# A change to a kernel

A Trainium2 kernel in raw Bass. Each change is traced through the code before it is run; then its result is given, and at the end why.

## The inputs

From the reference program:

~~~python
D_MODEL = 2048
BATCH = 1
SEQ = 256
DEPTH = 1
DEC_BATCH = 8
DEC_SEQ = 4
PAST_LEN = 256
PAGE_SIZE = 128
GDN_HEADS = 8
GDN_DK = 128
GDN_DV = 128
GDN_CONV = 4
GDN_CHUNK = 64
GDN_QK_W = GDN_HEADS * GDN_DK
GDN_V_W = GDN_HEADS * GDN_DV
DSA_HEADS = 8
DSA_KV_HEADS = 2
DSA_HEAD_DIM = 128
IDX_HEADS = 8
IDX_DIM = 64
IDX_SCALE = IDX_HEADS ** -0.5 * IDX_DIM ** -0.5
DSA_TOPK = 256
Q_BLOCK = 128
ROPE_THETA = 500000.0
ROPE_FRACTION = 4
D_FF = 5632
FFN_CONV = 3
NORM_EPS = 1e-6
kernel_name = "hybrid_gdn_dsa_convffn_decode_step"
~~~

The reference program's inputs, by name, type and shape:

~~~text
x_prompt: float32 [1, 256, 2048]
x_sample: float32 [8, 4, 2048]
c_prompt: float32 [1, 2048]
c_sample: float32 [8, 2048]
cache_k: float32 [1, 20, 128, 2, 128]
cache_v: float32 [1, 20, 128, 2, 128]
cache_idx_k: float32 [1, 20, 128, 64]
page_table: int32 [8, 2]
state_gdn: float32 [1, 8, 8, 128, 128]
state_gdn_conv: float32 [1, 8, 3, 3072]
state_ffn_conv: float32 [1, 8, 2, 11264]
w_ada: float32 [1, 2048, 12288]
b_ada: float32 [1, 12288]
g_norm1: float32 [1, 2048]
w_in: float32 [1, 2048, 10328]
w_gdn_conv: float32 [1, 4, 3072]
a_log: float32 [1, 8]
dt_bias: float32 [1, 8]
g_gdn_norm: float32 [1, 128]
w_gdn_out: float32 [1, 1024, 2048]
w_dsa_out: float32 [1, 1024, 2048]
w_o: float32 [1, 2048, 2048]
g_norm2: float32 [1, 2048]
w_up: float32 [1, 2048, 11264]
w_ffn_conv: float32 [1, 3, 11264]
b_ffn_conv: float32 [1, 11264]
w_down: float32 [1, 5632, 2048]
g_final: float32 [2048]
~~~

## The kernel

This version passes the check below. Parts that the changes do not touch are left out, as marked.

~~~python
from contextlib import ExitStack
import numpy as np
import concourse.bass as bass
from concourse import mybir
P = 128
D_MODEL, SEQ, DB, TS = 2048, 256, 8, 4
PAGE, PAST, NPOOL = 128, 256, 20
H, DK, CONV = 8, 128, 4
QH, KV, HD = 8, 2, 128
IH, ID = 8, 64
D_FF, FCONV = 5632, 3
ROPE_THETA, EPS = 500000.0, 1e-6
NS = DB * TS
N = SEQ + NS
NC = 1 + DB
NCP = NC + NC % 2
# ... lines 17 to 21 left out
QKV_T, Z_T, DSA_T = 3 * H, H, 16
# ... lines 23 to 26 left out
LV = 7
L_S = PAST + TS
TOPK_P, TOPK_S = min(256, SEQ // 4), min(256, L_S // 4)
IDX_SCALE = IH ** -0.5 * ID ** -0.5
NEG_MASK, NEG_TAKEN, BIG = -2.0e38, -3.0e38, 1.0e30
# ... lines 32 to 42 left out
PHASES = [("ada1", 2 * KT // CT * (KT // KS)), ("small", KT // KS), ("dsa", DSA_T // CT * (KT // KS)), ("z", Z_T // CT * (KT // KS)),
# ... lines 44 to 58 left out
UNITS = KV + QH
# ... lines 60 to 64 left out
def in_slot(j):
    n, s = divmod(j, KT // KS)
    if N_DSA <= n < N_Z:
        return BASE["dsa"] + D_ORDER[n - N_DSA] * (KT // KS) + s
# ... lines 69 to 78 left out
TB = 4
# ... lines 80 to 82 left out
TURN_COL = 4 * P - CT * TB * NCP
# ... lines 84 to 94 left out
    total, at, gaps = sum(w[k] for k in FILL), 0, [[] for _ in range(NPOS)]
# ... lines 96 to 104 left out
def mix_slot(j):
    kind, i = KIND[j]
    if kind == "A":
        return BASE["ada2"] + TB * (KT // KS) * (i // KT) + i % KT // KS
# ... lines 109 to 133 left out
def constants():
    f = np.float32
    c = {}
    c["ident"] = np.eye(P, dtype=f)
    c["ones"] = np.ones((P, P), f)
    j, i = np.meshgrid(np.arange(P), np.arange(P), indexing="ij")
    c["neg"] = np.where(i >= j, 0.0, -BIG).astype(f)
    c["lev"] = np.stack([((i >> (l + 1)) == (j >> (l + 1))) & (((i >> l) & 1) == 1) & (((j >> l) & 1) == 0)
                         for l in range(LV)], 1).astype(f)
    hj, js, hi_, is_ = j // NS, j % NS, i // NS, i % NS
    same = (hj == hi_) & (js % DB == is_ % DB)
    tj, ti = js // DB, is_ // DB
# ... lines 146 to 154 stand in the diff
    rot_m = np.zeros((P, 2, P), f)
    for n, d in enumerate((HD, ID)):
        rot = d // 4
        half = rot // 2
        inv = (f(ROPE_THETA) ** (-np.arange(half, dtype=f) * f(2.0 / rot))).astype(f)
        ang = (pos[None, :] * inv[:, None]).astype(f)
        cos, sin = np.cos(ang).astype(f), np.sin(ang).astype(f)
# ... lines 162 to 164 left out
            tab[o:o + half, 2 * n + 1] = tab[o + half:o + rot, 2 * n + 1] = sin
            for a in range(half):
                rot_m[o + half + a, n, o + a] = -1.0
                rot_m[o + a, n, o + half + a] = 1.0
    c["rope"], c["rotm"] = tab, rot_m
# ... lines 170 to 189 stand in the diff
DEAD = ("rope", "rotm", "causal", "causal_s")
def decoder_step(nc, A, O):
    f32, f32r, i32 = mybir.dt.float32, mybir.dt.float32r, mybir.dt.int32
    ALU, ACT, AX = mybir.AluOpType, mybir.ActivationFunctionType, mybir.AxisListType
    ds = bass.ds
    ctx = ExitStack()
    with ctx:
        base0 = ((nc.sbuf_base + 31) // 32) * 32
        class Place:
            def __init__(self, at):
                self.at = at
            def take(self, name, shape, dt=f32):
                size = 4 * int(np.prod(shape[1:]))
                t = nc.alloc_sbuf_tensor_at(name, shape, dt, offset=self.at)
                self.at += (size + 31) // 32 * 32
                return t
        fixed = Place(base0)
        consts_at = fixed.at
        consts = fixed.take("consts", [P, sum(CONST_SIZE.values())])
        cv, off = {}, 0
        for name, size in CONST_SIZE.items():
            if name == DEAD[0]:
                dead_at = (consts_at + 4 * off + 31) // 32 * 32
                dead_end = consts_at + 4 * (off + sum(CONST_SIZE[d] for d in DEAD))
            cv[name] = consts[:, off:off + size]
            off += size
# ... lines 216 to 222 stand in the diff
        causal_s, sel, eps_c, one_c = cv["causal_s"], cv["sel"], cv["eps"], cv["one"]
        vec = fixed.take("vec", [P, V_ALL])
        ada = fixed.take("ada", [P, 6 * KT, NC])
        c_f = fixed.take("c_f", [P, KT, NCP])
        ptab = fixed.take("ptab", [1, DB * (PAST // PAGE)], i32)
# ... lines 228 to 262 left out
        dsa = pl.take("dsa", [P, DSA_T, N])
        small_at = pl.at
        ikk = pl.take("ikk", [P, N])
        sm_iw = pl.take("sm_iw", [H, N])
# ... lines 267 to 269 left out
        ip = Place(in_at)
        ccx = ip.take("ccx", [P, QKV_T, NS])
        ctmp = ip.take("ctmp", [P, QKV_T, DB])
        wk_s = Place(ip.at).take("wk_s", [P, L_S])
        wsel = Place(ip.at + 4 * 272).take("wsel", [P, 2, P])
        ctl = ip.take("ctl", [P, QKV_T, HI_S])
        cpt = ip.take("cpt", [P, QKV_T, CONV - 1])
        ik_c = Place(ip.at).take("ik_c", [P, DB // 2, L_S])
        cy = ip.take("cy", [P, 2, CT, N])
        rt = ip.take("rt", [P, CT, N])
        bias_p = ip.take("bias_p", [P, P + SEQ])
        bias_s = ip.take("bias_s", [P, L_S])
        s_p = ip.take("s_p", [P, P + SEQ])
        s_s = ip.take("s_s", [P, L_S])
        p_t = ip.take("p_t", [P, 3, P])
        stat = ip.take("stat", [P, 4, 3])
        vtok = ip.take("vtok", [P, 2, KV * HD])
        vtok_s = ip.take("vtok_s", [P, KV * HD])
        pn = ip.take("pn", [P, NS])
        pn_t = ip.take("pn_t", [P, P])
        o_n = ip.take("o_n", [P, 2, P])
# ... lines 291 to 307 stand in the diff
        sm_b = zp.take("sm_b", [H, N])
        sm_t = zp.take("sm_t", [H, 2, N])
        rel = zp.take("rel", [P, 4, SEQ])
# ... lines 311 to 317 stand in the diff
        hs = Place(ht_at).take("hs", [P, KT, NS])
        np_.at += 4 * HB * N
        hf = np_.take("hf", [P, HB, SEQ])
        amul = np_.take("amul", [P, KT, NC])
        gp = Place(ring_at + 2 * 4 * KS * CT * P)
# ... lines 323 to 331 left out
        sqs = sq_.take("sqs", [P, 2 * H, NS])
# ... lines 333 to 335 left out
        rows_q = Place(gq.at).take("rows_q", [H, 4, H, NS])
# ... lines 337 to 387 left out
        hcx = fh.take("hcx", [P, 2 * FT, NS])
        htmp = Place(ht_at).take("htmp", [P, 2 * FT, DB])
        for q_ in (pl, gq, tp, fh):
            assert q_.at <= nc.sbuf_usable_end, (q_.at, nc.sbuf_usable_end)
        bank = [ctx.enter_context(nc.psum_tensor(f"bank{i}", [P, 512], f32)) for i in range(8)]
# ... lines 393 to 415 left out
        G = {n: sem("gdn_" + n) for n in (
            "pe rq tr sq ssq ln rowm e dec kend nv t bt xs us s1c r1 o rs on ot og oh ol spout").split()}
        Q = {n: sem("quad_" + n) for n in "pe kqv e dec nv t bt xs ksc r us o rs on up og oh ol".split()}
        sin, sout = [sem("quad_sin0"), sem("quad_sin1")], [sem("quad_sout0"), sem("quad_sout1")]
        g_steps = ["bc", "kt", "vt"] + [f"{n}{l}" for l in range(LV) for n in ("x", "dt")] + ["u0", "s1", "ks", "u1", "s2"]
# ... lines 421 to 424 left out
        X = {n: sem("dsa_" + n) for n in (
            "load raw rot rotd v l8 iwt iwd sw idx rel acc iqm sidx srel ssc newk ikl kvl vt vtd clr qm "
# ... lines 427 to 490 left out
        def _(sp):
# ... lines 492 to 498 left out
            def load_four(r, use, at, k):
                sp.wait_ge(raw_free[r], use + 1)
                sp.dma_start(raw_m[r], A["stream"][ds(at, TB, step=KT // KS), :, k * CT * P:(k + 1) * CT * P].rearrange("s p n -> p s n")).then_inc(raw_in[r], 16)
# ... lines 502 to 509 left out
            def gather_kv(k):
# ... lines 511 to 513 left out
                sp.dma_start(v_c[:, b, g, :],
                              A["cv"][ds(pid, 1), :, :].rearrange("s p n -> (s p) n")).then_inc(X["kvl"], 16)
# ... lines 516 to 597 left out
        def _(act):
# ... lines 599 to 773 left out
            for n in range(1, N_IN + 1):
# ... lines 775 to 779 left out
                elif n - 1 < N_QKV or n == N_IN:
                    if n - 1 == N_Z:
                        act.wait_ge(X["acc"], 2 * IH)
# ... lines 783 to 789 left out
                if n == 2:
                    act.wait_ge(X["iwt"], 1)
                    A_(iw_t[:, :, :].rearrange("p c n -> p (c n)"), bank[6][:, 0:2 * IH], ACT.Copy, scale=IDX_SCALE)
                    A_(iwc[:, :], bank[6][:, 2 * IH:2 * IH + 2], ACT.Copy, scale=IDX_SCALE).then_inc(X["iwd"], 1)
                if n == 3:
                    rows_b()
                if n == 4:
                    act.wait_ge(X["rotd"], 3)
                    for s_ in range(2):
                        act.dma_start(iq_sw[ID * s_:ID * (s_ + 1), :, :],
                                      dsa[ID * (1 - s_):ID * (2 - s_), 12:12 + IH // 2, SEQ:]).then_inc(X["sw"], 16)
                    act.dma_start(O["ik"], ikk[0:ID, :]).then_inc(out_done, 16)
                if n == 5:
# ... lines 803 to 805 left out
                    A_(vtok_s[0:NS, :], bank[5][0:NS, 0:KV * HD], ACT.Copy).then_inc(X["vtd"], 1)
                    act.wait_ge(X["rotd"], 4)
                    act.dma_start(O["k"], dsa[:, QH:QH + KV, :].rearrange("p k n -> p (k n)")).then_inc(out_done, 16)
                    act.dma_start(O["v"], dsa[:, QH + KV:QH + 2 * KV, :].rearrange("p k n -> p (k n)")).then_inc(out_done, 16)
# ... lines 810 to 823 left out
                if n == 7:
                    for s_ in range(2):
                        act.wait_ge(X["sidx"], s_ + 1)
                        A_(rel_s[:, s_, :], bank[6 + s_][:, 0:L_S], ACT.Relu).then_inc(X["srel"], 1)
# ... lines 828 to 858 left out
            def pair_act(u, k):
# ... lines 860 to 862 left out
                if k in range(2, 2 + 2 * LV, 2):
                    l = (k - 2) // 2
                    act.wait_ge(G["pe"], g_pe(u, f"x{l}"))
                    if l == 0:
                        act.wait_ge(G["bt"], LV * u + 2)
# ... lines 868 to 1041 left out
        def _(dve):
            V = nc.vector
            T_, S_, STT, CP = V.tensor_tensor, V.tensor_scalar, V.scalar_tensor_tensor, V.tensor_copy
            row = lambda a: a.rearrange("p k n -> p (k n)")
            def cond_copy(n):
# ... lines 1047 to 1049 left out
                CP(cond_2[n % 2][:, :], bank[2 * (n % 2)][:, 0:CT * P]).then_inc(cond_cp, 1)
# ... lines 1051 to 1066 left out
            def scale_x(q):
                xq = x[:, 4 * q:4 * q + 4, :]
                T_(xq, xq, bank[7][:, 0:N].unsqueeze(1).to_broadcast([P, 4, N]), ALU.mult).then_inc(xr_ready, 1)
# ... lines 1070 to 1117 left out
            of_b16 = lambda a: a.unsqueeze(2).to_broadcast([P, KT, TS, DB])
            def second_scale():
                STT(amul[:, :, :], ada[:, 4 * KT:5 * KT, :], 1.0, vec[:, V_G2:V_G2 + KT].unsqueeze(2).to_broadcast([P, KT, NC]), ALU.add, ALU.mult)
                dve.drain()
            def second_samples(ks, count):
                T_(hs_p[:, ks, :], hs[:, ks, :], bank[7][:, SEQ:N].unsqueeze(1).to_broadcast([P, count, NS]), ALU.mult)
                dve.drain()
                sh = ada[:, 3 * KT + ks.start:3 * KT + ks.stop, 1:NC].unsqueeze(2).to_broadcast([P, count, TS, DB])
# ... lines 1126 to 1133 left out
            def second_norm():
                ka, kb = slice(0, 4), slice(4, KT)
# ... lines 1136 to 1152 left out
            bc4 = lambda a, s: a.to_broadcast(s)
            def cos_part(n):
# ... lines 1155 to 1160 left out
                if n == 0:
                    CP(sm_a[:, :], bank[1][0:H, 0:N])
                    CP(sm_b[:, :], bank[1][32:32 + H, 0:N])
                    CP(sm_iw[:, :], bank[1][64:64 + H, 0:N])
# ... lines 1165 to 1177 left out
            def rows_part():
                dve.wait_ge(row_act, 1)
                STT(sm_t[:, 1, :], sm_t[:, 0, :], 0.0, sm_a[:, :], ALU.max, ALU.add)
                S_(sm_b[:, :], sm_b[:, :], 1.0, None, ALU.add)
                dve.drain()
                V.memset(sm_t[:, 0, :], 1.0)
                S_(sm_t[:, 1, :], sm_t[:, 1, :], heads_v[:, 0:1], -1.0, ALU.mult, ALU.mult)
                V.reciprocal(rows[:, 1, :], sm_b[:, :])
                dve.drain()
                for c in range(2):
                    V.tensor_tensor_scan(rows[:, 0, c * P:(c + 1) * P], sm_t[:, 0, 0:P], sm_t[:, 1, c * P:(c + 1) * P], 0.0,
                                         ALU.mult, ALU.add)
                CP(rows[:, 0, SEQ:SEQ + DB], sm_t[:, 1, SEQ:SEQ + DB])
                for t in range(1, TS):
# ... lines 1192 to 1195 left out
                for c in range(2):
                    S_(rows[:, 3, c * P:(c + 1) * P], rows[:, 0, c * P:(c + 1) * P], rows[:, 0, (c + 1) * P - 1:(c + 1) * P], None, ALU.subtract)
                T_(rows[:, 3, SEQ:].rearrange("p (t b) -> p t b", b=DB), rows[:, 0, SEQ:].rearrange("p (t b) -> p t b", b=DB),
                   rows[:, 0, N - DB:N].unsqueeze(1).to_broadcast([H, TS, DB]), ALU.subtract).then_inc(row_dve, 1)
            def accumulate(m):
                dve.wait_ge(X["rel"], m + 1)
                c, h_ = divmod(m, IH)
                out_ = sc_p[:, 0:P] if c == 0 else sc_p[:, P:]
                in_, w_ = rel[:, m % 4, 0:P if c == 0 else SEQ], iw_t[:, c, h_:h_ + 1]
                if h_ == 0:
                    S_(out_, in_, w_, None, ALU.mult)
                else:
                    STT(out_, in_, w_, out_, ALU.mult, ALU.add)
                dve.drain()
# ... lines 1210 to 1223 stand in the diff
                for s_, w_, t8 in which:
                    V.max(out=t8, in_=w_ if r else s_)
                dve.drain()
                for s_, w_, t8 in which:
                    V.match_replace(out=w_, in_to_replace=t8, in_values=w_ if r else s_, imm_value=NEG_TAKEN)
# ... lines 1229 to 1235 left out
            def prompt_bias():
                T_(wk_p[:, :], wk_p[:, :], sc_p[:, :], ALU.not_equal)
                dve.drain()
                S_(sc_p[:, 0:P], causal[:, 0, 0:P], 0.0, None, ALU.is_gt)
                S_(sc_p[:, P:], causal[:, 1, :], 0.0, None, ALU.is_gt)
                dve.drain()
                T_(wk_p[:, :], wk_p[:, :], sc_p[:, :], ALU.mult)
                dve.drain()
                S_(bias_p[:, :], wk_p[:, :], BIG, -BIG, ALU.mult, ALU.add)
                dve.drain()
            def sample_bias():
                s_, w_, t8 = sets[2]
                V.max(out=t8, in_=w_)
                dve.drain()
                V.memset(t8[:, TOPK_S - TOPK_P:], -NEG_TAKEN)
                dve.drain()
                V.match_replace(out=w_, in_to_replace=t8, in_values=w_, imm_value=NEG_TAKEN)
# ... lines 1253 to 1255 left out
                S_(s_, causal_s, 0.0, None, ALU.is_gt)
                dve.drain()
                T_(w_, w_, s_, ALU.mult)
                dve.drain()
                S_(bias_s[:, :], w_, BIG, -BIG, ALU.mult, ALU.add)
# ... lines 1261 to 1268 stand in the diff
                dve.wait_ge(X["s"], u + 1)
                if u < KV:
                    T_(s_s[:, :], bank[4][:, 0:L_S], bias_s[:, :], ALU.add)
                    dve.drain()
                    V.tensor_reduce(stat[:, 2, 2:3], s_s[:, :], AX.X, ALU.max)
                    dve.drain()
                    S_(stat[:, 0, 2:3], stat[:, 2, 2:3], -(HD ** -0.5), None, ALU.mult)
# ... lines 1276 to 1278 left out
                    T_(pn[:, :].rearrange("p (t b) -> p t b", b=DB), s_s[:, PAST:].unsqueeze(2).to_broadcast([P, TS, DB]),
                       cv["pnm"].rearrange("p (t b) -> p t b", b=DB), ALU.mult)
# ... lines 1281 to 1285 left out
                V.tensor_reduce(stat[:, 2, 0:1], s_p[:, 0:P], AX.X, ALU.max)
                V.tensor_reduce(stat[:, 2, 1:2], s_p[:, P:], AX.X, ALU.max)
                dve.drain()
                S_(stat[:, 0, 0:2], stat[:, 2, 0:2], -(HD ** -0.5), None, ALU.mult)
                dve.drain()
# ... lines 1291 to 1300 stand in the diff
            def out_part(u):
                dve.wait_ge(X["o"], u + 1)
                if u < KV:
                    V.reciprocal(stat[:, 3, 2:3], stat[:, 1, 2:3])
                    dve.drain()
                    S_(o_n[:, 0, :], bank[6][:, 0:P], stat[:, 3, 2:3], None, ALU.mult)
                else:
                    V.reciprocal(stat[:, 3, 0:2], stat[:, 1, 0:2])
                    dve.drain()
                    for c in range(2):
                        S_(o_n[:, c, :], bank[6][:, c * P:(c + 1) * P], stat[:, 3, c:c + 1], None, ALU.mult)
                dve.drain()
                dve.sem_inc(X["on"], 1)
            def keep_part(u):
                dve.wait_ge(X["ot"], u + 1)
                if u < KV:
                    ps = bank[7][:, 0:P].rearrange("p (h n) -> p h n", h=hg_)
                    hi_ = do_r[:, hg_ * u:hg_ * (u + 1), SEQ:]
                    CP(hi_, ps)
# ... lines 1320 to 1322 left out
                else:
                    h = u - KV
                    CP(do_r[:, h, 0:SEQ], bank[7][:, 0:SEQ])
# ... lines 1326 to 1329 left out
            def history():
                dve.wait_ge(const_in, 80)
                h0, h1, h2 = (ccx[:, :, m * DB:(m + 1) * DB] for m in range(CONV - 1))
                wq = lambda w_: vec[:, V_WC + w_ * QKV_T:V_WC + (w_ + 1) * QKV_T].unsqueeze(2).to_broadcast([P, QKV_T, DB])
# ... lines 1334 to 1367 left out
            def sample_rows():
                dve.wait_ge(row_act, 2)
                for m in range(4):
                    T_(rows_q[:, m, :, :], rows[:, m, SEQ:].unsqueeze(1).to_broadcast([H, H, NS]),
                       sel[0:H, :].unsqueeze(2).to_broadcast([H, H, NS]), ALU.mult)
                for c in range(2):
                    S_(em[:, c, :], sel[0:H, :], rows[:, 2, c * P + P - 1:c * P + P], None, ALU.mult)
                dve.drain()
                dve.sem_inc(G["rq"], 1)
            def head_rows(u):
                for hh in range(2):
                    last = S_(rows_m[:, hh, :], rows[:, 0, 0:SEQ], sel[0:H, 2 * u + hh:2 * u + hh + 1], None, ALU.mult)
                last.then_inc(G["rowm"], 1)
            def first_tables():
                dve.wait_ge(G["tr"], 1)
                CP(tb[:, 0:4, :].rearrange("p m n -> p (m n)"), bank[6][:, 0:4 * NT])
                CP(eend[:, :], bank[6][:, P:P + H * DB + 2 * H])
                CP(rows[:, 3, 0:SEQ], rows_q[:, 0, :, :].rearrange("p h n -> p (h n)"))
                dve.drain()
                head_rows(0)
                S_(tb[:, T_NE, :], tb[:, T_E, :], -1.0, None, ALU.mult)
                for s in range(2):
                    S_(fb[:, s, :], cv["bcol"], t_q(T_F, s), None, ALU.mult)
                dve.drain()
            def last_tables():
                dve.wait_ge(G["ln"], 1)
                T_(tb[:, T_D, :], ik_t[:, :], tb[:, T_B, :], ALU.mult)
                S_(tb[:, T_C, :], tb[:, T_C, :], DK ** -0.5, None, ALU.mult)
                dve.drain()
            def mix_clear():
                V.memset(bank[2][:, 0:CT * P], 0.0).then_inc(cond_cp, 1)
# ... lines 1399 to 1410 stand in the diff
            dve.sem_inc(conv_z, 1)
            sin_part(0)
            cos_part(1)
            rows_part()
            sin_part(1)
# ... lines 1416 to 1422 stand in the diff
            accumulate(0)
            accumulate(1)
            sin_part(3)
            for m in range(2, IH):
                accumulate(m)
            for m in range(KV):
                CP(kt_c[:, :, m, PAST:L_S], dsa[:, QH + m, SEQ:].rearrange("p (t b) -> p b t", b=DB))
            dve.drain()
            dve.sem_inc(X["newk"], 1)
            accumulate(IH)
            accumulate(IH + 1)
            dve.wait_ge(X["sw"], 32)
            for u in range(2):
                pr = slice(ID * u, ID * (u + 1))
                CP(ik_c[pr, :, PAST:L_S], ikk[pr, SEQ:].rearrange("p (t q u) -> p q u t", q=DB // 2, u=2)[:, :, u, :])
                iqm_half(u)
                accumulate(IH + 2 + 2 * u)
                accumulate(IH + 3 + 2 * u)
            dve.drain()
            dve.sem_inc(X["iqm"], 1)
            accumulate(2 * IH - 2)
            accumulate(2 * IH - 1)
# ... lines 1445 to 1457 left out
            T_(sc_s[:, :], bank[6][:, 0:L_S], causal_s, ALU.min)
# ... lines 1459 to 1493 left out
            def mix_copy(g):
# ... lines 1495 to 1497 left out
                CP(cond_t[:, :], bank[2][:, 0:CT * P]).then_inc(cond_cp, 1)
            def mix_bias(g):
                t = 2 * KT + CT * TB * g
                qc = lambda a: a.rearrange("p (q c) n -> p q c n", c=CT)
                dve.wait_ge(cond_done, 2 * KT // CT + g + 1)
                T_(qc(ada[:, t:t + CT * TB, :]),
                   bank[7][:, TURN_COL:TURN_COL + CT * TB * NCP].rearrange("p (c q n) -> p q c n", c=CT, q=TB)[:, :, :, 0:NC],
                   qc(vec[:, V_BADA + t:V_BADA + t + CT * TB].unsqueeze(2).to_broadcast([P, CT * TB, NC])), ALU.add).then_inc(ada_free, 1)
# ... lines 1506 to 1514 left out
            def pair_scale(u):
                dve.wait_ge(G["rs"], u + 1)
                for ch in range(4):
                    S_(o_t[:, ch, :], o_t[:, ch, :], rsq[:, ch:ch + 1], t_p(T_C, u, ch), ALU.mult, ALU.mult)
# ... lines 1519 to 1531 left out
            def level_mask(l):
                T_(bt[:, l % 2, :, :], ch4(bank[6][:, :]), lev[:, l, :].unsqueeze(1).to_broadcast([P, 4, P]), ALU.mult).then_inc(G["bt"], 1)
            def pair_dve(u, k):
                if k == 0:
                    dve.wait_ge(G["pe"], g_pe(u, "bc"))
                    for ch in range(4):
                        last = STT(dec[:, ch, :], bank[3][:, ch * P:(ch + 1) * P], t_p(T_GC, u, ch), cv["neg"], ALU.subtract, ALU.min)
                    last.then_inc(G["e"], 1)
                    dve.wait_ge(G["pe"], g_pe(u, "kt"))
                    for ch in range(4):
                        last = S_(kend[:, ch, :], bank[4][:, ch * P:(ch + 1) * P], t_p(T_F, u, ch), None, ALU.mult)
# ... lines 1543 to 1572 left out
                if k == 17:
                    dve.wait_ge(G["pe"], g_pe(u, "s1"))
                    CP(st_p[:, :, :].rearrange("p h n -> p (h n)"), bank[3][:, 0:2 * P]).then_inc(G["s1c"], 1)
# ... lines 1576 to 1602 left out
            def quad_dve(s, k):
                col = lambda m: bank[7][:, m * P:(m + 1) * P]
                if k == 0:
                    dve.wait_ge(Q["pe"], q_pe(s, "kt"))
                    STT(e_s[:, :], col(0), t_q(T_GC, s), cv["neg_s"], ALU.subtract, ALU.min).then_inc(Q["e"], 1)
# ... lines 1608 to 1615 left out
                    T_(bt_s[:, :, :], col(1).unsqueeze(1).to_broadcast([P, 2, P]), lev_s, ALU.mult).then_inc(Q["bt"], 1)
                if k == 1:
                    dve.wait_ge(Q["pe"], q_pe(s, "vt"))
                    S_(nv_s[:, :], col(0), t_q(T_N, s), None, ALU.mult).then_inc(Q["nv"], 1)
# ... lines 1620 to 1626 left out
                if k == 9:
                    dve.wait_ge(Q["pe"], q_pe(s, "kss", 3))
                    CP(ks_c[:, :, :].rearrange("p m n -> p (m n)"), bank[7][:, 0:2 * P]).then_inc(Q["ksc"], 1)
# ... lines 1630 to 1636 left out
                if k == 14:
                    dve.wait_ge(Q["rs"], s + 1)
                    S_(o_s[:, :], o_s[:, :], rsq_s[:, :], t_q(T_C, s), ALU.mult, ALU.mult).then_inc(Q["on"], 1)
# ... lines 1640 to 1784 left out
        def _(pe):
            MM = nc.tensor.matmul
            row = lambda a: a.rearrange("p k n -> p (k n)")
            def tr(out, in_, n):
                return nc.tensor.transpose(out, in_, ident[0:n, 0:n])
# ... lines 1790 to 1792 left out
            def cond(n, s_):
# ... lines 1794 to 1797 left out
                for k in range(KS):
                    last = MM(bank[2 * (n % 2)][32 * k:32 * k + NCP, 0:CT * P], c_f[:, s_ * KS + k, :], raw[r][:, k, :],
                              start=(s_ == 0), stop=(s_ == KT // KS - 1))
                last.then_inc(raw_free[r], 1)
            def cond_four(j, g, k):
# ... lines 1803 to 1806 left out
                for q in range(TB):
                    last = MM(bank[2][32 * q:32 * q + NCP, 0:CT * P], c_f[:, k, :], raw_m[r][:, q, :], start=(k == 0), stop=(k == KT - 1))
                last.then_inc(raw_free[r], 1)
            def turn(n):
# ... lines 1811 to 1814 left out
                for c in range(CT):
                    last = MM(bank[2 * bs + 1][:, (2 * c + q) * NCP:(2 * c + q + 1) * NCP], cond_2[n % 2][:, c * P:(c + 1) * P],
                              cv["fold1"], start=True, stop=True)
# ... lines 1818 to 1853 left out
            def norm_part(n, s_):
                pe.wait_ge(sq_ready, 4 + (n - 1) * KT + s_ + 1)
                MM(bank[7][:, 0:N], ones, sq[:, s_ % 2, :], start=(s_ == 0), stop=(s_ == KT - 1)).then_inc(sq_used, 1)
# ... lines 1857 to 1859 left out
            def first_sum(q):
                pe.wait_ge(sq_sum, q + 1)
                last = MM(bank[7][:, 0:N], ones, sq1[:, 4 * q, :], start=(q == 0), stop=(q == 3))
# ... lines 1863 to 1881 left out
                    ins = MM(bank[4 + c][:, 0:N], rotm[:, kind, :], rt[:, c, :], start=True, stop=True)
                ins.then_inc(X["rot"], 1)
            def weights_t():
                pe.wait_ge(X["l8"], 1)
# ... lines 1886 to 1892 stand in the diff
                pe.wait_ge(X["v"], 1)
                pe.wait_ge(X["rotd"], 4)
                for c in range(2):
                    for m in range(KV):
                        tr(bank[4][:, (c * KV + m) * P:(c * KV + m + 1) * P], dsa[:, QH + KV + m, c * P:(c + 1) * P], P)
                for m in range(KV):
                    ins = tr(bank[5][0:NS, m * P:(m + 1) * P], dsa[:, QH + KV + m, SEQ:], P)
                ins.then_inc(X["vt"], 1)
            def index_unit(m):
# ... lines 1902 to 1906 left out
                c, h_ = divmod(m, IH)
                pr = slice(ID * (h_ % 2), ID * (h_ % 2) + ID)
                w_ = P if c == 0 else SEQ
                MM(bank[6 + m % 2][:, 0:w_], dsa[pr, 12 + h_ // 2, c * P:(c + 1) * P], ikk[pr, 0:w_],
                   start=True, stop=True).then_inc(X["idx"], 1)
            def index_samples():
                pe.wait_ge(X["rel"], 2 * IH)
# ... lines 1914 to 1922 stand in the diff
                for hg in range(2):
                    ins = MM(bank[6][:, 0:L_S], wsel[:, hg, :], rel_s[:, hg, :], start=(hg == 0), stop=(hg == 1))
                ins.then_inc(X["ssc"], 1)
            def unit_scores(u):
                if u < KV:
                    pe.wait_ge(X["qm"], u + 1)
# ... lines 1929 to 1937 stand in the diff
                    MM(bank[4][:, 0:P], dsa[:, h, 0:P], kt_h[:, 0:P], start=True, stop=True)
                    ins = MM(bank[4][:, P:P + SEQ], dsa[:, h, P:SEQ], kt_h[:, 0:SEQ], start=True, stop=True)
                ins.then_inc(X["s"], 1)
            def unit_turn(u):
                pe.wait_ge(X["p"], u + 1)
                if u < KV:
                    pe.wait_ge(X["pn"], u + 1)
                    for g in range(2):
                        tr(bank[5][:, g * P:(g + 1) * P], s_s[:, g * P:(g + 1) * P], P)
                    ins = tr(bank[5][0:NS, 2 * P:3 * P], pn[:, :], P)
                else:
                    for c in range(3):
                        ins = tr(bank[5][:, c * P:(c + 1) * P], s_p[:, c * P:(c + 1) * P], P)
                ins.then_inc(X["pt"], 1)
            def unit_values(u):
# ... lines 1953 to 1962 stand in the diff
                    vt = lambda c: vtok[:, c, kv * HD:(kv + 1) * HD]
                    pe.wait_ge(X["pts"], h + 1)
                    MM(bank[6][:, 0:P], p_t[:, 0, :], vt(0), start=True, stop=True)
                    MM(bank[6][:, P:2 * P], p_t[:, 1, :], vt(0), start=True, stop=False)
                    ins = MM(bank[6][:, P:2 * P], p_t[:, 2, :], vt(1), start=False, stop=True)
                ins.then_inc(X["o"], 1)
            def unit_back(u):
# ... lines 1970 to 1977 stand in the diff
                pe.wait_ge(G["rq"], 1)
                pe.wait_ge(X["end"], UNITS)
                for m in range(4):
                    for c in range(2):
                        tr(bank[6][:, m * NT + c * H:m * NT + (c + 1) * H], rows[:, m, c * P:(c + 1) * P], H)
                    for s in range(2):
                        MM(bank[6][:, m * NT + 2 * H + s:m * NT + 2 * H + s + 1],
                           rows_q[:, m, 4 * s:4 * s + 4, :].rearrange("p h n -> p (h n)"), ones[0:H, 0:1], start=True, stop=True)
                MM(bank[6][:, P:P + H * DB].rearrange("p (h b) -> p h b", h=H), ones[0:H, :], rows_q[:, T_E, :, NS - DB:], start=True, stop=True)
                MM(bank[6][:, P + H * DB:P + H * DB + 2 * H], ones[0:H, :], em[:, :, :].rearrange("p c h -> p (c h)"),
                   start=True, stop=True).then_inc(G["tr"], 1)
            def token_sums(part):
# ... lines 1990 to 1994 left out
                for h in range(H):
                    MM(bank[7][:, m * NT + c * H + h:m * NT + c * H + h + 1], sqp[:, t + h, c * P:(c + 1) * P], ones[:, 0:1],
                       start=True, stop=True)
                ins = MM(bank[7][:, m * NT + 2 * H + c:m * NT + 2 * H + c + 1],
                         sqs[:, t + 4 * c:t + 4 * c + 4, :].rearrange("p h n -> p (h n)"), ones[:, 0:1], start=True, stop=True)
# ... lines 2000 to 2052 left out
            def fill_turn(g, done):
# ... lines 2054 to 2057 left out
                for c in range(CT):
                    last = MM(bank[7][:, TURN_COL + c * TB * NCP:TURN_COL + (c + 1) * TB * NCP], cond_t[:, c * P:(c + 1) * P],
                              cv["folds"], start=True, stop=True)
# ... lines 2061 to 2083 left out
            def pair_back(u):
                pe.wait_ge(G["on"], u + 1)
                for ch in range(4):
                    ins = tr(blk(5, ch), o_t[:, ch, :], P)
                ins.then_inc(G["ot"], 1)
            def pair_pe(u, k):
# ... lines 2090 to 2111 left out
                if k in range(2, 2 + 2 * LV, 2):
                    l = (k - 2) // 2
                    pe.wait_ge(G["t"], (LV + 1) * u + l + 1)
                    pe.wait_ge(G["bt"], LV * u + l + 1)
# ... lines 2116 to 2118 left out
                if k in range(3, 3 + 2 * LV, 2):
                    l = (k - 3) // 2
                    pe.wait_ge(G["xs"], LV * u + l + 1)
                    if l == 0:
                        pe.wait_ge(G["bt"], LV * u + 2)
# ... lines 2124 to 2131 left out
                if k == 16:
                    pe.wait_ge(G["t"], (LV + 1) * (u + 1))
# ... lines 2134 to 2164 left out
            def quad_pe(s, k):
                v2 = lambda a, b: a.rearrange("p m (t b) -> p m t b", b=DB)[:, :, :, b]
                if k == 0:
# ... lines 2168 to 2175 left out
                    tr(blk(7, 3), kqv[:, 0, :], P).then_inc(Q["pe"], 1)
                if k == 1:
                    pe.wait_ge(Q["bt"], s + 1)
                    tr(blk(7, 0), kqv[:, 2, :], P).then_inc(Q["pe"], 1)
# ... lines 2180 to 2200 left out
                if k == 10:
                    pe.wait_ge(Q["ksc"], s + 1)
                    tr(blk(7, 2), ks_c[:, 0, :], P)
                    tr(blk(7, 3), ks_c[:, 1, :], P).then_inc(Q["pe"], 1)
# ... lines 2205 to 2210 left out
                if 13 <= k < 21:
# ... lines 2212 to 2216 left out
                    pr = slice(NS * (m // 2), NS * (m // 2 + 1))
# ... lines 2218 to 2220 left out
                if k == 21:
                    pe.wait_ge(Q["up"], 8 * s + 8)
                    pe.wait_ge(Q["on"], s + 1)
                    tr(blk(7, 0), o_s[:, :], P).then_inc(Q["pe"], 1)
# ... lines 2225 to 2286 left out
def kernel(**inputs):
    import concourse.bacc as bacc
    from concourse.bass_utils import run_bass_kernel_spmd
    I = {k: np.asarray(v) for k, v in inputs.items()}
# ... lines 2291 to 2358 left out
    ip, isa = split(tokens(o["ik"], 1))
# ... lines 2360 to 2369 left out
~~~

## The check

Each version is built for the chip and then run in the instruction-level simulator with its race detector on. The run must end, and the outputs must be finite and agree with the reference within bounds. A version can fail by a data race, a semaphore race, a deadlock, NaN or inf, wrong values, a read of memory that it has not written, or a refusal by the build. The simulator fills memory that was never written with NaN and refuses most reads of bytes that still belong to an earlier tile.

## Change 1, to the kernel above

~~~diff
--- before.py
+++ after.py
@@ -146,9 +146,9 @@
     c["neg_s"] = np.where(same & (ti >= tj), 0.0, -BIG).astype(f)
     c["lev_s"] = np.stack([same & ((ti >> 1) == (tj >> 1)) & ((ti & 1) == 1) & ((tj & 1) == 0),
                            same & ((ti >> 1) == 1) & ((tj >> 1) == 0)], 1).astype(f)
-    c["pnm"] = (np.arange(P)[:, None] % DB == np.arange(NS)[None, :] % DB).astype(f)
-    mb = (np.arange(NS)[None, :] % DB == np.arange(DB)[:, None]).astype(f)
-    c["maskb"] = np.broadcast_to(mb[None], (P, DB, NS)).copy()
+    row_c, row_t, row_b = np.arange(P) // NS, np.arange(P) % DB // 2, np.arange(P) % 2
+    row_n = row_t * DB + 2 * row_c + row_b
+    c["pnm"] = (row_n[:, None] % DB == np.arange(NS)[None, :] % DB).astype(f)
     c["bcol"] = (np.arange(P)[:, None] % DB == np.arange(DB)[None, :]).astype(f)
     pos = np.concatenate([np.arange(SEQ), PAST + np.repeat(np.arange(TS), DB)]).astype(f)
     tab = np.zeros((P, 4, N), f)
@@ -170,20 +170,19 @@
     q = np.arange(P)[:, None, None] + P * np.arange(2)[None, :, None]
     c["causal"] = np.where(np.arange(SEQ)[None, None, :] <= q, -NEG_TAKEN, NEG_MASK).astype(f)
     cs = np.full((P, L_S), -NEG_TAKEN, f)
-    t = np.arange(P) % NS // DB
-    cs[:, PAST:] = np.where(np.arange(TS)[None, :] <= t[:, None], -NEG_TAKEN, NEG_MASK)
+    cs[:, PAST:] = np.where(np.arange(TS)[None, :] <= row_t[:, None], -NEG_TAKEN, NEG_MASK)
     c["causal_s"] = cs
     sel = np.zeros((P, H), f)
     sel[:H] = np.eye(H)
     c["sel"] = sel
-    c["tsel"] = (np.arange(P)[:, None] % NS == np.arange(NS)[None, :]).astype(f)
+    c["tsel"] = (row_n[:, None] == np.stack([row_n[NS * q:NS * q + DB] for q in range(DB // 2)]).reshape(-1)[None, :]).astype(f)
     c["folds"], c["fold1"] = np.zeros((P, TB, NCP), f), np.zeros((P, NCP), f)
     for g in range(TB):
         c["folds"][32 * g:32 * g + NCP, g] = c["fold1"][32 * g:32 * g + NCP] = np.eye(NCP)
     c["eps"] = np.full((P, 1), EPS, f)
     c["one"] = np.ones((P, 1), f)
     return c
-CONST_SIZE = {"ident": P, "ones": P, "folds": TB * NCP, "fold1": NCP, "eps": 1, "one": 1, "neg": P, "lev": LV * P, "neg_s": P, "lev_s": 2 * P, "pnm": NS, "maskb": DB * NS,
+CONST_SIZE = {"ident": P, "ones": P, "folds": TB * NCP, "fold1": NCP, "eps": 1, "one": 1, "neg": P, "lev": LV * P, "neg_s": P, "lev_s": 2 * P, "pnm": NS,
               "bcol": DB, "rope": 4 * N, "rotm": 2 * P, "causal": 2 * SEQ, "causal_s": L_S,
               "sel": H, "tsel": NS}
 CONST_1 = 2 * P + (TB + 1) * NCP + 2
@@ -216,7 +215,6 @@
         ident, ones = cv["ident"], cv["ones"]
         lev = cv["lev"].rearrange("p (l i) -> p l i", l=LV)
         lev_s = cv["lev_s"].rearrange("p (l i) -> p l i", l=2)
-        maskb = cv["maskb"].rearrange("p (b i) -> p b i", b=DB)
         rope = cv["rope"].rearrange("p (m n) -> p m n", m=4)
         rotm = cv["rotm"].rearrange("p (m n) -> p m n", m=2)
         causal = cv["causal"].rearrange("p (c k) -> p c k", c=2)
@@ -291,17 +289,17 @@
         iw_t = ip.take("iw_t", [P, 2, IH])
         iwc = ip.take("iwc", [P, 2])
         top8 = ip.take("top8", [P, 3, 8])
-        lhs8 = Place(ip.at).take("lhs8", [IH, IH, NS])
+        lhs8 = Place(ip.at).take("lhs8", [IH, 2, P])
         iq_sw = Place(ip.at + 4 * IH * NS).take("iq_sw", [P, IH // 2, NS])
         rel_s = Place(ip.at + 4 * (IH + IH // 2) * NS).take("rel_s", [P, 2, L_S])
-        q_m = ip.take("q_m", [P, DB, QH // KV, NS])
+        q_m = ip.take("q_m", [P, 2, P])
         sc_s = ip.take("sc_s", [P, L_S])
         assert ip.at <= qkv_at, (ip.at, qkv_at)
         jp = Place(qkv_at)
         kt_c = jp.take("kt_c", [P, DB, KV, L_S])
-        p_tm = jp.take("p_tm", [P, 2, DB, P])
+        wk_p = Place(jp.at).take("wk_p", [P, P + SEQ])
+        p_tm = jp.take("p_tm", [P, 2, 2, P])
         sc_p = jp.take("sc_p", [P, P + SEQ])
-        wk_p = Place(jp.at - 4 * (P + SEQ) - 4 * 2 * DB * P).take("wk_p", [P, P + SEQ])
         assert jp.at <= z_at
         zp = Place(z_at)
         sm_a = zp.take("sm_a", [H, N])
@@ -311,7 +309,7 @@
         assert zp.at <= dsa_at
         tp = Place(tail_at)
         v_c = tp.take("v_c", [P, DB, PAST // PAGE, KV * HD])
-        iqm = tp.take("iqm", [P, 2, DB // 2, IH // 2, NS])
+        iqm = tp.take("iqm", [P, 2, P])
         np_ = Place(rows_at)
         sq = np_.take("sq", [P, 2, N])
         ht_at = np_.at
@@ -1210,14 +1208,12 @@
                 dve.sem_inc(X["acc"], 1)
             def iqm_half(u):
                 pr = slice(ID * u, ID * (u + 1))
-                mb = maskb[pr, :, :].rearrange("p (q u) n -> p q u n", u=2)[:, :, u, :]
                 for same in (1, 0):
                     v_ = u if same else 1 - u
                     src = dsa[pr, 12:12 + IH // 2, SEQ:] if same else iq_sw[pr, :, :]
-                    for hg in range(2):
-                        out_ = iqm[pr, hg, :, :, :].rearrange("p q (k v) n -> p q k v n", v=2)[:, :, :, v_, :]
-                        T_(out_, src[:, 2 * hg:2 * hg + 2, :].unsqueeze(1).to_broadcast([ID, DB // 2, 2, NS]),
-                           mb.unsqueeze(2).to_broadcast([ID, DB // 2, 2, NS]), ALU.mult)
+                    for g in range(2):
+                        CP(iqm[pr, g, :].rearrange("p (c k v t b) -> p c k v t b", c=DB // 2, k=2, v=2, b=2)[:, :, :, v_, :, u],
+                           src[:, 2 * g:2 * g + 2, :].rearrange("p k (t c b) -> p c k t b", c=DB // 2, b=2)[:, :, :, :, u])
             sets = [(sc_p[:, 0:P], wk_p[:, 0:P], top8[:, 0, :]), (sc_p[:, P:], wk_p[:, P:], top8[:, 1, :]),
                     (sc_s[:, :], wk_s[:, :], top8[:, 2, :])]
             def take_eight(r, which):
@@ -1261,8 +1257,9 @@
                 dve.drain()
             hg_ = QH // KV
             def mask_q(kv):
-                T_(q_m[:, :, :, :], dsa[:, hg_ * kv:hg_ * (kv + 1), SEQ:].unsqueeze(1).to_broadcast([P, DB, hg_, NS]),
-                   maskb.unsqueeze(2).to_broadcast([P, DB, hg_, NS]), ALU.mult)
+                for b in range(2):
+                    CP(q_m[:, b, :].rearrange("p (c h t b) -> p c h t b", c=DB // 2, h=hg_, b=2)[:, :, :, :, b],
+                       dsa[:, hg_ * kv:hg_ * (kv + 1), SEQ:].rearrange("p h (t c b) -> p c h t b", c=DB // 2, b=2)[:, :, :, :, b])
                 dve.drain()
                 dve.sem_inc(X["qm"], 1)
             def scores_part(u):
@@ -1291,10 +1288,9 @@
                 dve.sem_inc(X["m"], 1)
             def mask_p(u):
                 dve.wait_ge(X["pt"], u + 1)
-                for g in range(2):
-                    T_(p_tm[:, g, :, :].rearrange("p b (h n) -> p b h n", h=hg_),
-                       bank[5][:, g * P:(g + 1) * P].rearrange("p (h n) -> p h n", h=hg_).unsqueeze(1).to_broadcast([P, DB, hg_, NS]),
-                       maskb.unsqueeze(2).to_broadcast([P, DB, hg_, NS]), ALU.mult)
+                for b in range(2):
+                    CP(p_tm[:, :, b, :].rearrange("p g (j b) -> p g j b", b=2)[:, :, :, b],
+                       bank[5][:, 0:2 * P].rearrange("p (g j b) -> p g j b", g=2, b=2)[:, :, :, b])
                 CP(pn_t[0:NS, :], bank[5][0:NS, 2 * P:3 * P])
                 dve.drain()
                 dve.sem_inc(X["ptm"], 1)
@@ -1399,12 +1395,18 @@
             dve.wait_ge(const_in, 64)
             cos_part(0)
             dve.sem_inc(small_done, 1)
-            T_(lhs8[:, :, :], sm_iw[:, SEQ:].unsqueeze(1).to_broadcast([IH, IH, NS]),
-               sel[0:IH, :].unsqueeze(2).to_broadcast([IH, IH, NS]), ALU.mult)
+            for g in range(2):
+                for c in range(DB // 2):
+                    T_(lhs8[:, g, :].rearrange("p (c h t b) -> p c h t b", c=DB // 2, h=hg_, b=2)[:, c, :, :, :],
+                       sm_iw[:, SEQ:].rearrange("p (t c b) -> p c t b", c=DB // 2, b=2)[:, c, :, :].unsqueeze(1).to_broadcast([IH, hg_, TS, 2]),
+                       sel[0:IH, 4 * g:4 * g + 4].unsqueeze(2).unsqueeze(3).to_broadcast([IH, hg_, TS, 2]), ALU.mult)
             dve.drain()
             dve.sem_inc(X["l8"], 1)
             V.memset(vtok_s[:, :], 0.0)
             V.memset(pn_t[:, :], 0.0)
+            V.memset(q_m[:, :, :], 0.0)
+            V.memset(p_tm[:, :, :, :], 0.0)
+            V.memset(iqm[:, :, :], 0.0)
             V.memset(ccx[:, :, HI_S:], 0.0)
             dve.drain()
             dve.sem_inc(X["clr"], 1)
@@ -1416,7 +1418,8 @@
             cos_part(2)
             dve.wait_ge(X["iwd"], 1)
             for hg in range(2):
-                S_(wsel[:, hg, :].rearrange("p (h n) -> p h n", h=hg_), cv["tsel"].unsqueeze(1).to_broadcast([P, hg_, NS]),
+                S_(wsel[:, hg, :].rearrange("p (c h n) -> p c h n", h=hg_, n=DB),
+                   cv["tsel"].rearrange("p (c n) -> p c n", n=DB).unsqueeze(2).to_broadcast([P, P // NS, hg_, DB]),
                    iwc[:, hg:hg + 1], None, ALU.mult)
             sin_part(2)
             cos_part(3)
@@ -1886,7 +1889,7 @@
                 for c in range(2):
                     tr(bank[6][:, c * IH:(c + 1) * IH], sm_iw[:, c * P:(c + 1) * P], IH)
                 for hg in range(2):
-                    ins = MM(bank[6][:, 2 * IH + hg:2 * IH + hg + 1], lhs8[:, 4 * hg:4 * hg + 4, :].rearrange("p h n -> p (h n)"),
+                    ins = MM(bank[6][:, 2 * IH + hg:2 * IH + hg + 1], lhs8[:, hg, :],
                              ones[0:IH, 0:1], start=True, stop=True)
                 ins.then_inc(X["iwt"], 1)
             def values_t():
@@ -1914,9 +1917,8 @@
                 pe.wait_ge(X["iqm"], 1)
                 pe.wait_ge(X["ikl"], 16 * DB * (PAST // PAGE))
                 for hg in range(2):
-                    for q in range(DB // 2):
-                        ins = MM(bank[6 + hg][:, 0:L_S], iqm[:, hg, q, :, :].rearrange("p h n -> p (h n)"), ik_c[:, q, :],
-                                 start=(q == 0), stop=(q == DB // 2 - 1))
+                    for c in range(DB // 2):
+                        ins = MM(bank[6 + hg][NS * c:NS * (c + 1), 0:L_S], iqm[:, hg, NS * c:NS * (c + 1)], ik_c[:, c, :], start=True, stop=True)
                     ins.then_inc(X["sidx"], 1)
             def sample_scores():
                 pe.wait_ge(X["srel"], 2)
@@ -1929,9 +1931,10 @@
                     if u == 0:
                         pe.wait_ge(X["newk"], 1)
                         pe.wait_ge(X["kvl"], 16 * 2 * DB * (PAST // PAGE))
-                    for b in range(DB):
-                        ins = MM(bank[4][:, 0:L_S], q_m[:, b, :, :].rearrange("p h n -> p (h n)"), kt_c[:, b, u, :],
-                                 start=(b == 0), stop=(b == DB - 1))
+                    for b in range(2):
+                        for c in range(DB // 2):
+                            ins = MM(bank[4][NS * c:NS * (c + 1), 0:L_S], q_m[:, b, NS * c:NS * (c + 1)], kt_c[:, 2 * c + b, u, :],
+                                     start=(b == 0), stop=(b == 1))
                 else:
                     h = u - KV
                     kt_h = dsa[:, QH + h // (QH // KV), :]
@@ -1953,10 +1956,14 @@
                 if u < KV:
                     pe.wait_ge(X["ptm"], u + 1)
                     pe.wait_ge(X["vtd"], 1)
+                    rows_c = lambda c: slice(NS * c, NS * (c + 1))
                     for g in range(2):
-                        for b in range(DB):
-                            MM(bank[6][:, 0:P], p_tm[:, g, b, :], v_c[:, b, g, u * HD:(u + 1) * HD], start=(g == 0 and b == 0), stop=False)
-                    ins = MM(bank[6][:, 0:P], pn_t[:, :], vtok_s[:, u * HD:(u + 1) * HD], start=False, stop=True)
+                        for b in range(2):
+                            for c in range(DB // 2):
+                                MM(bank[6][rows_c(c), 0:P], p_tm[:, g, b, rows_c(c)], v_c[:, 2 * c + b, g, u * HD:(u + 1) * HD],
+                                   start=(g == 0 and b == 0), stop=False)
+                    for c in range(DB // 2):
+                        ins = MM(bank[6][rows_c(c), 0:P], pn_t[:, rows_c(c)], vtok_s[:, u * HD:(u + 1) * HD], start=False, stop=True)
                 else:
                     h = u - KV
                     kv = h // (QH // KV)
@@ -1970,8 +1977,13 @@
                 pe.wait_ge(X["on"], u + 1)
                 if u:
                     pe.wait_ge(X["end"], u)
-                for c in range(1 if u < KV else 2):
-                    ins = tr(bank[7][:, c * P:(c + 1) * P], o_n[:, c, :], P)
+                if u < KV:
+                    for h in range(QH // KV):
+                        ins = MM(bank[7][:, NS * h:NS * (h + 1)], o_n[:, 0, :],
+                                 ident.rearrange("p (c h t b) -> p h t c b", h=QH // KV, t=TS, b=2)[:, h, :, :, :], start=True, stop=True)
+                else:
+                    for c in range(2):
+                        ins = tr(bank[7][:, c * P:(c + 1) * P], o_n[:, c, :], P)
                 ins.then_inc(X["ot"], 1)
             def token_rows():
                 pe.wait_ge(row_act, 2)
~~~

### Trace

1. Hunks in order.
 - Constants: `pnm`, `causal_s` and `tsel` take a new row order, row = 32c + 8h + 2t + b. `maskb` goes, along with its `CONST_SIZE` entry and its view.
 - Placement: `lhs8` becomes [8, 2, 128], `q_m` [P, 2, 128], `p_tm` [P, 2, 2, 128] and `iqm` [P, 2, 128]. `wk_p` is placed at `Place(jp.at)` just before `p_tm`.
 - DVE bodies: `iqm_half`, `mask_q` and `mask_p` become strided copies that write only one value of b per slot.
 - DVE main line: `lhs8` is built by eight `T_`. Memsets of `q_m`, `p_tm` and `iqm` are added after `X["l8"]` is raised. `wsel` is rebuilt.
 - PE: `weights_t` reads `lhs8[:, hg, :]`. Sample scores, index scores and values write 32-partition strips of banks 4, 6 and 7. `unit_back` uses permuted identity columns into bank 7.

2. Row order. For row 0: c=0, t=0, b=0, so `row_n` = 0. For row 45 = 32+8+4+1: `row_c` = 1, `row_t` = 45 % 8 // 2 = 2, `row_b` = 1, so `row_n` = 16+2+1 = 19, that is t=2 and sample 3. For row 127: c=3, t=3, b=1, giving 24+6+1 = 31. `mask_q` writes `(c h t b)` from `p h (t c b)`, the same decomposition. `causal_s` uses `row_t`, which is right for the new order. `pnm` compares sample numbers modulo 8, also consistent.

3. `tsel` and `wsel`. Column 8q + j of `tsel` equals `row_n[32q + j]`, the token of strip q, head 0, position j. `wsel` repeats strip c of `tsel` over `hg_` = 4 heads, giving columns `(c h n)` = 128. Each index row therefore reaches its token's four head copies. The shapes match: [P, 4, 4, 8] on both sides.

4. Strip matmuls. For `unit_scores`, c=0 writes bank 4 partitions 0:32, and c=3 writes 96:128, each 260 columns = 1040 B, within a 2 KiB bank. For b=0, `start` clears only the quadrants written; for b=1 the strip accumulates. The Trainium skill's PSUM page makes the zero region one bank times the written quadrants, so strip c=1's `start` does not clear the bits of strip c=0. Output starts of 0/32/64/96 are legal column tile positions. In `unit_values` each strip starts at g=0, b=0 and stops with the `pn_t` matmul; five matmuls per strip, correctly flagged.

5. `unit_back`. `ident` viewed as `p h t c b` for one h selects columns 32c+8h+2t+b in the order t, c, b, so 32 columns come out in token order 8t+2c+b. `keep_part` reads bank 7 as `(h n)` with n=32, which agrees. This is a regular matmul with fp32 operands, 32 output columns per head, four disjoint column ranges, and nothing accumulates.

6. Placement of `lhs8` and `q_m`. The lines are `lhs8 = Place(ip.at).take("lhs8", [IH, 2, P])`, then `iq_sw = Place(ip.at + 4 * IH * NS)`, then `q_m = ip.take("q_m", [P, 2, P])`. `Place(ip.at)` does not advance `ip`, so both begin at the same offset A. `lhs8` is 2 × 128 × 4 = 1024 B on partitions 0-7; `q_m` is 1024 B on all 128 partitions, from A to A+1024. The overlap is total on partitions 0-7. `iq_sw` starts at A + 4·8·32 = A+1024, so it no longer overlaps `q_m`.

7. Who writes and reads A..A+1024, and in what order? On DVE the eight `T_` write `lhs8`, then come `dve.drain()` and `dve.sem_inc(X["l8"], 1)`, then `V.memset(vtok_s...)`, `V.memset(pn_t...)` and the new `V.memset(q_m[:, :, :], 0.0)`. On PE `weights_t` does `pe.wait_ge(X["l8"], 1)`, issues four transposes and then reads `lhs8[:, hg, :]` as the stationary operand for hg = 0 and 1, raising `X["iwt"]` on the last.
 PE cannot read before `l8` = 1, and DVE goes straight on from raising it. Is there a DVE wait that covers the PE read? The printed run from the `sem_inc` to the memset contains none. A wait linked to that read is `dve.wait_ge(X["iwd"], 1)`, which ACT raises after its own `act.wait_ge(X["iwt"], 1)`; DVE reaches it only after the memsets and `X["clr"]`. The write and the two reads are thus unordered.

8. Is that hazard new? Before the change the first `q_m` write was `mask_q`, a `T_` of `dsa`, called for the sample units, well after `X["iwd"]`. The early memset is what moves the write up. The read is certain to happen, as `iwc` is copied from `bank[6][:, 2 * IH:2 * IH + 2]`. Engines run independently and are ordered only by semaphores, as the architecture overview of the Trainium skill states. If the memset lands first, `iwc` becomes 0; in either timing the pair is unordered.

9. `sc_s` now begins at A+1024 and ends near A+2064, on top of `iq_sw` and the first part of `rel_s` (A+1536 to A+3616). `sc_s` is written from `bank[6]` after the sample scores that read `rel_s`. The wait before `T_(sc_s...)` is in an omitted line, though bank 6 there holds the result of the matmul that raises `X["ssc"]`. No fault is claimed here.

10. `wk_p` and `p_tm`. `wk_p` starts at the same byte as `p_tm` and covers 384 floats of its 512: slots g0b0, g0b1 and g1b0. The memset of `p_tm` precedes every `accumulate`, hence every top-k write of `wk_p`. `mask_p` fills only the columns whose b matches the slot, whereas the old code wrote all of `p_tm`. If `prompt_bias` runs before `mask_p(0)`, the 0/1 values of `S_(bias_p..., wk_p...)`'s input stay in the other columns, which the value matmuls read. The call order is in omitted lines, so this is a probable second fault.

11. `iqm` is zeroed early at `tail_at`, after `v_c`. `iqm_half(u)` writes, on partitions 64u..64u+63, only columns with b = u, so the zeros are needed. Neighbours of that region at that time are in omitted lines; no claim.

12. Weighing. The index, mask and strip arithmetic holds. The unordered pair in step 7, a DVE `memset` of `q_m` against PE reads of `lhs8` on the same bytes, occurs early and on every schedule, ahead of the `p_tm` residue of step 10. The forecast is that the race detector reports a data race in SBUF between that memset and `weights_t`.

Verdict before the run: it fails with a data race (chance of passing: 4 in 100).

### Result

The version failed with a data race.

~~~text
RaceCondition: Single-core race (core 0)
READ(lhs8_106) without proper synchronization with prior op WRITE(q_m_109) which is DVE instruction #81, but this READ is only synchronized with DVE instructions through #78.
Prior Instruction I-5581 : DVE Memset out=[dt.float32@q_m_109_set:[[256, 128], [1, 256]]] mode=Const constant=0 
Current Instruction I-9354 :  PE Matmult out=[dt.float32@bank6_set+16:[[512, 128], [1, 1]]] in=[dt.float32@consts_49_set+128:[[3976, 8], [1, 1]], dt.float32@lhs8_106_set:[[256, 8], [1, 128]]] start_tensor_calc=True stop_tensor_calc=True tile_size=(32, 128) tile_position=(0, 0) 
~~~

## Trying a fix

Step 7 found it: `q_m_109`'s memset (I-5581, DVE #81) is unordered with PE's `lhs8_106` read (I-9354), synchronized only through #78. Zeroing must follow `X["iwd"]`. The other two early memsets move likewise; a separate `wk_p` cures step 10's likely residue.

~~~diff
--- before.py
+++ after.py
@@ -298,5 +298,5 @@
         jp = Place(qkv_at)
         kt_c = jp.take("kt_c", [P, DB, KV, L_S])
-        wk_p = Place(jp.at).take("wk_p", [P, P + SEQ])
+        wk_p = jp.take("wk_p", [P, P + SEQ])
         p_tm = jp.take("p_tm", [P, 2, 2, P])
         sc_p = jp.take("sc_p", [P, P + SEQ])
@@ -1405,7 +1405,4 @@
             V.memset(vtok_s[:, :], 0.0)
             V.memset(pn_t[:, :], 0.0)
-            V.memset(q_m[:, :, :], 0.0)
-            V.memset(p_tm[:, :, :, :], 0.0)
-            V.memset(iqm[:, :, :], 0.0)
             V.memset(ccx[:, :, HI_S:], 0.0)
             dve.drain()
@@ -1418,4 +1415,5 @@
             cos_part(2)
             dve.wait_ge(X["iwd"], 1)
+            V.memset(q_m[:, :, :], 0.0)
             for hg in range(2):
                 S_(wsel[:, hg, :].rearrange("p (c h n) -> p c h n", h=hg_, n=DB),
@@ -1436,4 +1434,7 @@
             accumulate(IH + 1)
             dve.wait_ge(X["sw"], 32)
+            V.memset(p_tm[:, :, :, :], 0.0)
+            V.memset(iqm[:, :, :], 0.0)
+            dve.drain()
             for u in range(2):
                 pr = slice(ID * u, ID * (u + 1))
~~~

`iwd` follows ACT's wait on `iwt`, which PE's last `lhs8` read raises, so the memset of `q_m` is ordered. The zeros of `iqm` are drained before its copies. After `kt_c` the three tiles take 1536 + 2048 + 1536 = 5120 B, against 9728 B before the change. The main risk is an unprinted user of the bytes where `p_tm` and `sc_p` now lie, or of the smaller `sc_s` overlay. A pass is likely. Chance of passing: 80 in 100.

The patched version passed the check.

The run confirms that the patched version passes the check; it was not run on a chip. The patch cures the race: DVE zeroes `q_m` behind a wait it already had. It gives up the byte sharing of `wk_p` and `p_tm`. The try's "Zeroing must follow `X["iwd"]`" is too strict: the memset must be ordered after PE's last read of `lhs8`, and `X["iwd"]` is one wait that does this. Another cure would give `lhs8` bytes of its own. The hunks for `p_tm`, `iqm` and `wk_p` were not tested alone. The forecast's "smaller `sc_s` overlay" is wrong: `sc_s` keeps its size and only starts lower.

## Why change 1 failed

The rule comes from the message and the Trainium skill's architecture overview: two engines touching the same bytes, at least one of them writing, need a semaphore between them. Before the change no early write of `q_m` stood in the printed main line, which is likely what protected `lhs8`.

On a chip the memset could zero the stationary operand before PE loads it, spoiling `iwc`; timing decides. Not run.

The trace in hindsight. The forecast was right. Steps 6 and 7 decided it: equal offsets, and no DVE wait between raising `X["l8"]` and the `q_m` memset.

Step 7 is false where it says PE "issues four transposes": `for c in range(2)` with one `tr` each issues two.

Step 8's "well after `X["iwd"]`" for `mask_q` rests on calls left out. The printed main line up to the `iwd` wait has no such call.

Step 10's second fault hangs on omitted call order and no run tested it alone. The patched version excludes it, because `wk_p = jp.take(...)` advances past those bytes and leaves the `p_tm` zeros alone. The result does not settle it for the failing version. Step 9's overlap of `sc_s` with `iq_sw` and `rel_s` remains in the patched version, which passed.

To carry over. When a write is added or moved earlier on bytes that another buffer shares, check that it is ordered after every earlier access to that other buffer by another engine, by a wait or a chain of waits. That the reader waited for the buffer's own writer is not enough.
